# A change to a kernel

A Trainium2 kernel in raw Bass. Each change is traced through the code before it is run; then its result is given, and at the end why.

## The inputs

From the reference program:

~~~python
D_MODEL = 2048
BATCH = 1
SEQ = 256
DEPTH = 2
CHUNK = 64
N_A = max(1, DEPTH // 2)
N_B = DEPTH - N_A
EPS = 1e-6
PLE_DIM = 256
D_FF = 4 * D_MODEL
SSM_EXPAND = 2
D_INNER = SSM_EXPAND * D_MODEL
SSM_HEADDIM = 64
SSM_HEADS = D_INNER // SSM_HEADDIM
SSM_GROUPS = 8
SSM_STATE = 128
CONV_W = 4
GN = SSM_GROUPS * SSM_STATE
CONV_DIM = D_INNER + 2 * GN
IN_PROJ_DIM = D_INNER + CONV_DIM + SSM_HEADS
MLA_HEADS = 16
QK_NOPE = 128
QK_ROPE = 64
QK_HEAD = QK_NOPE + QK_ROPE
V_HEAD = 128
Q_LORA = 512
KV_LORA = 512
ROPE_THETA = 10000.0
Q_BLOCK = 128
kernel_name = 'yoco_mamba2_mla_hybrid'
~~~

The reference program's inputs, by name, type and shape:

~~~text
x: float32 [1, 256, 2048]
p: float32 [2, 1, 256, 256]
positions: int32 [1, 256]
ln_mix: float32 [2, 2048]
ln_mlp: float32 [2, 2048]
mlp_w1: float32 [2, 2048, 8192]
mlp_w2: float32 [2, 8192, 2048]
ple_norm: float32 [2, 2048]
ple_gate_w: float32 [2, 2048, 2048]
ple_proj_w: float32 [2, 256, 2048]
ssm_in_w: float32 [1, 2048, 10304]
ssm_conv_w: float32 [1, 4, 6144]
ssm_conv_b: float32 [1, 6144]
ssm_dt_bias: float32 [1, 64]
ssm_a_log: float32 [1, 64]
ssm_d: float32 [1, 64]
ssm_norm: float32 [1, 4096]
ssm_out_w: float32 [1, 4096, 2048]
kv_in_norm: float32 [2048]
w_dkv: float32 [2048, 512]
ckv_norm: float32 [512]
w_kr: float32 [2048, 64]
w_uk: float32 [512, 2048]
w_uv: float32 [512, 2048]
k_nope_norm: float32 [128]
k_rope_norm: float32 [64]
w_dq: float32 [1, 2048, 512]
cq_norm: float32 [1, 512]
w_uq: float32 [1, 512, 3072]
q_nope_norm: float32 [1, 128]
q_rope_norm: float32 [1, 64]
mla_out_w: float32 [1, 2048, 2048]
~~~

## The kernel

This version passes the check below. Parts that the changes do not touch are left out, as marked.

~~~python
import math
from contextlib import ExitStack, contextmanager
import numpy as np
import concourse.bass as bass
from concourse import mybir
F32, F32R, BF16, I32 = mybir.dt.float32, mybir.dt.float32r, mybir.dt.bfloat16, mybir.dt.int32
ALU, ACT, AX = mybir.AluOpType, mybir.ActivationFunctionType, mybir.AxisListType
P = 128
TOK, NT = 256, 2
D = 2048
KT = D // P
D_FF = 4 * D
PLE = 256
EPS = 1e-6
D_INNER, HEADS, HDIM, GROUPS, STATE, CONV_W = 2 * D, 64, 64, 8, 128, 4
# ... lines 16 to 21 left out
MH, NOPE, ROPE, VH, LORA = 16, 128, 64, 128, 512
QH = NOPE + ROPE
HALF = ROPE // 2
QUADS, QUAD = 4, 4
THETA = 10000.0
SCALE = float(QH) ** -0.5
NB = D // 512
RAW, SPL = 8, 4
# ... lines 30 to 42 left out
class Walk:
# ... lines 44 to 49 left out
    def tick(self, name):
        k = self.k.get(name, 0)
        self.k[name] = k + 1
        return k
    def now(self, name, less=0):
        return self.at(name, self.k.get(name, 0) - less)
# ... lines 56 to 79 left out
def trunk_kernel(nc, x, p, positions, ln_mix, ln_mlp, mlp_w1, mlp_w2, ple_norm, ple_gate_w, ple_proj_w,
# ... lines 81 to 84 left out
    with ctx:
# ... lines 86 to 91 left out
        xa = sb("xa_hi", [P, KT, TOK], F32R), sb("xa_lo", [P, KT, TOK], F32R)
        ya = sb("ya_hi", [P, KT, TOK], F32R), sb("ya_lo", [P, KT, TOK], F32R)
        raw = sb("raw", [P, RAW, 2, 512])
        w_hi, w_lo = sb("w_hi", [P, SPL, 2, 512], F32R), sb("w_lo", [P, SPL, 2, 512], F32R)
        pt = sb("pt_hi", [P, 2, TOK], F32R), sb("pt_lo", [P, 2, TOK], F32R)
        ident, upper = sb("ident", [P, P]), sb("upper", [P, P])
# ... lines 98 to 101 left out
        hq = sb("hq", [P, 10, HEADS])
        cos, sin = sb("cos", [P, NT, HALF]), sb("sin", [P, NT, HALF])
        ssq, rstd = sb("ssq", [P, 6, NT, NB]), sb("rstd", [P, 6, NT])
        power = sb("power", [P, 6, 16])
        r_sb, sq_sb, tmp = sb("r_sb", [P, NT, 512]), sb("sq_sb", [P, NT, 512]), sb("tmp", [P, 4, TOK])
# ... lines 107 to 121 left out
        bct = part(2, GROUPS, TOK)
        late = at[0]
# ... lines 124 to 126 left out
        bg, cbo = part(2, TOK), part(P)
        hqg, gng, gcv, ysum, yroot = part(10, GH), part(4), part(5, 4), part(NT), part(NT)
        xs_t = r_sb[:, :, :].rearrange("p t n -> p (t n)").rearrange("p (a b) -> p a b", a=4)
# ... lines 130 to 135 left out
        at[0] = late
        pad = [part(NT, HEADS) for _ in range(4)]
# ... lines 138 to 140 left out
        qf, sqf = part(NT, QUAD * QH), part(NT, QUAD * QH)
        q8, sq8 = (v.rearrange("p t n -> p (t n)").rearrange("p (n d) -> p n d", d=QH) for v in (qf, sqf))
        ktm, vtm = part(NT, 512), part(NT, 512)
        k_t, q_t = (v[:, :, :].rearrange("p t n -> p (t n)").rearrange("p (a b) -> p a b", a=QUAD)
                    for v in (r_sb, sq_sb))
        qr_t = tmp[:, :, :]
        qrp, kr_t = part(NT * QUAD, P), part(TOK)
# ... lines 148 to 153 stand in the diff
        tp = ctx.enter_context(nc.psum_tensor("tp", [P, 4, TOK], F32))
        mid = [ctx.enter_context(nc.psum_tensor(f"mid{n}", [P, 512], F32)) for n in range(2)]
# ... lines 156 to 161 stand in the diff
        first_tmp = (tmp[:, :, :], k_t, q_t, tmp[:, :, :])
        s_raw = [sem(f"loaded{n}") for n in range(RAW)]
        S = {n: sem(n) for n in (
            "hi",
            "lo",
            "used",
# ... lines 168 to 172 left out
            "Tp",
            "r",
            "sq",
            "hadd",
            "sums",
# ... lines 178 to 183 stand in the diff
            "gc",
            "c0",
            "cv",
            "si",
            "gp",
# ... lines 189 to 194 left out
            "mm",
# ... lines 196 to 198 left out
            "ys",
            "yr",
            "yn",
            "Tyt",
            "pj",
            "gs",
            "outd",
            "ev",
            "csq",
            "crs",
            "cn",
            "Tkr",
            "krt",
            "hs",
            "st", "qrs",
            "qn", "kn",
# ... lines 215 to 229 left out
        def narrow(v):
            return v.rearrange("p k n -> p (k n)").rearrange("p (k n) -> p k n", n=64)
        @block.sync
        def _(sp):
            w = Walk(sp)
            def load(view, dst=lambda v: v):
                g = w.tick("G")
                if g >= RAW:
                    sp.wait_ge(S["lo"], w.at("G", g - RAW + 1))
                sp.dma_start(dst(raw[:, g % RAW]), view).then_inc(s_raw[g % RAW], 16)
            def unit(weight, cols, r0=0):
                v = row_tiles(weight)
                for k in range(KT // 2):
                    load(v[:, bass.ds(r0 + 2 * k, 2), cols])
            def rows4(weight, r0):
                v = row_tiles(weight)
                for n in range(NB):
# ... lines 247 to 266 left out
            load(row_tiles(in_w)[:, :, COL_DT:COL_DT + HEADS], narrow)
# ... lines 268 to 324 left out
        def _(pool):
            w = Walk(pool)
            def own(ins):
                ins.then_inc(S["po"], 1)
                w.tick("po")
                pool.wait_ge(S["po"], w.now("po"))
# ... lines 331 to 356 left out
            def stream_root(n):
                pool.wait_ge(S["sums"], (n + 1) * NB)
# ... lines 359 to 361 left out
                root(rstd[:, n], D, rstd[:, n]).then_inc(S["rs"], 1)
# ... lines 363 to 366 left out
            with w.rounds(GROUPS, {"po": 2}) as i:
                pool.wait_ge(S["cv"], i + 4)
                pool.tensor_copy(gcv, taps_t[:, :, bass.ds(i * 4, 4)]).then_inc(S["gc"], 1)
                pool.wait_ge(S["tm"], i + NB)
# ... lines 371 to 382 left out
            root(small[:, 4:6], ROPE, small[:, 10:12]).then_inc(S["crs"], 1)
# ... lines 384 to 386 left out
            with w.rounds(QUADS, {"po": 10}) as i:
# ... lines 388 to 401 left out
                pool.tensor_tensor(qrp4[:, :, :, HALF:ROPE], qrp4[:, :, :, HALF:ROPE], a, ALU.add)\
# ... lines 403 to 406 left out
            for n in range(NB):
                pool.wait_ge(S["hadd"], HADDS - NB + 1 + n)
                pool.dma_start(o[:, :, c512(512 * n)], h[:, :, c512(512 * n)]).then_inc(S["outd"], 16)
            pool.wait_ge(S["outd"], 16 * NB)
        @block.scalar
        def _(act):
            w = Walk(act)
            def own(ins):
                ins.then_inc(S["ac"], 1)
                w.tick("ac")
                act.wait_ge(S["ac"], w.now("ac"))
            def split(cols=512):
                g = w.tick("G")
                act.wait_ge(s_raw[g % RAW], w.at("G", g, RAW) * 16 + 16)
                if g >= SPL:
                    act.wait_ge(S["used"], w.at("G", g - SPL + 1))
                act.activation(w_hi[:, g % SPL, :, 0:cols], raw[:, g % RAW, :, 0:cols], ACT.Copy)\
                    .then_inc(S["hi"], 1)
            def unit(jobs=None, halves=8, cols=512):
                before = w.k.get("G", 0)
                for n in range(halves):
                    split(cols)
                    for job in (jobs or {}).get(n, ()):
                        job(before)
            def take(dst, pair, signal, func=ACT.Copy, n=None, late=0, root=None):
                def job(before):
                    act.wait_ge(S["used"], w.at("G", before + late))
                    for t in range(NT):
                        scale = 1.0 if n is None else rstd[:, n, t:t + 1]
                        last = act.activation(dst(t), acc[pair][t][:, 0:dst(t).free_size()], func, scale=scale)
                    w.tick(signal)
                    last.then_inc(S[signal], 1)
                return job
            def act_hi(dst, src=None, event=None):
                def job(before=None):
                    name = event or "tm"
                    act.wait_ge(S[name], w.at(name, w.tick(name) + 1))
                    w.tick("ahi")
                    act.activation(dst, tmp[:, :, :] if src is None else src, ACT.Copy)\
                        .then_inc(S["ahi"], 1)
                return job
            def squares(src, dst, signal):
# ... lines 449 to 451 left out
                w.busy["junk"] = signal, w.tick(signal) + 1
                for t in range(NT):
                    last = act.activation(junk[:, t, 0:src(t).free_size()], src(t), ACT.Square, accum_out=dst(t))
                last.then_inc(S[signal], 1)
            def sums(n, blk, event="hadd"):
                def job(before=None):
                    if event == "hadd":
                        act.wait_ge(S["hadd"], w.at("hadd", w.tick("hadd") + 1))
                    squares(lambda t: h[:, t, c512(512 * blk)], lambda t: ssq[:, n, t, blk:blk + 1], "sums")
                return job
            def tiles(dst, blk):
                return dst[0][:, 4 * blk:4 * blk + 4]
            for t in range(NT):
                act.dma_start(h[:, t], x[0, t * P:(t + 1) * P, :]).then_inc(S["xin"], 16)
            for n, v in enumerate((ssm_dt_bias[0], ssm_a_log[0], ssm_d[0], q_rope_norm[0], k_rope_norm)):
                act.dma_start(bc[:, n], v.partition_broadcast(P)).then_inc(S["loads"], 16)
            act.dma_start(pos_i[:, :], positions[0].rearrange("(t p) -> p t", p=P),
                          allow_slow_non_contiguous=True).then_inc(S["loads"], 16)
# ... lines 470 to 478 stand in the diff
                act.activation(cos[:, :, :], turns, ACT.Sin).then_inc(S["rope"], 1)
                act.wait_ge(S["rs"], 1)
            def softplus(before):
                act.wait_ge(S["dt_x"], 1)
                act.activation(pad[1], pad[1], ACT.Exp)
                act.activation(bc[:, 1], bc[:, 1], ACT.Exp).then_inc(S["dt_e"], 1)
                act.wait_ge(S["dt_u"], 1)
                act.activation(pad[3], pad[2], ACT.Ln).then_inc(S["dt_ln"], 1)
            def weights(before):
                act.wait_ge(S["dt_w"], 1)
                act.activation(hq[:, WGT:WGT + 2], pad[0], ACT.Exp).then_inc(S["dt_exp"], 1)
            def rows_out(pair, after_x=False):
                rows = take(lambda t: r_sb[:, t], pair, "xr", n=0)
                def job(before):
                    if after_x:
                        act.wait_ge(S["Tb"], w.at("Tb", w.tick("Tb") + 1))
                    rows(before)
                return job
            def conv_first(taps):
                def job(before=None):
                    act.wait_ge(S["Tc"], w.at("Tc", w.tick("Tc") + 1))
                    if taps is gcv:
                        act.wait_ge(S["gc"], w.at("gc", w.tick("gc") + 1))
                    for j in range(4):
                        last = act.activation(tmp[:, j], tp[:, j], ACT.Identity,
                                              scale=taps[:, CONV_W - 1, j:j + 1],
                                              bias=taps[:, CONV_W, j:j + 1])
                    w.tick("c0")
                    last.then_inc(S["c0"], 1)
                return job
            def conv_silu(dst):
                def job(before=None):
                    act.wait_ge(S["cv"], w.at("cv", w.tick("cv") + 1))
                    w.tick("si")
                    act.activation(dst, tmp[:, :, :], ACT.Silu).then_inc(S["si"], 1)
                return job
            def decays(b):
                def job(before=None):
                    act.wait_ge(S["seg"], w.at("seg", w.tick("seg") + 1))
                    if b == 0:
                        act.wait_ge(S["gp"], w.at("gp", w.tick("gp") + 1))
                    for n in range(GH):
                        last = act.activation(dec[b][:, n], mid[n // 4][:, P * (n % 4):P * (n % 4) + P],
                                              ACT.Exp, bias=hqg[:, NCS + b, n:n + 1])
                    w.tick("ex")
                    last.then_inc(S["ex"], 1)
                return job
            def cb_between(before=None):
                act.wait_ge(S["Tcb"], w.at("Tcb", w.tick("Tcb") + 1))
                w.tick("off")
                act.activation(cbo, tflat[:, P:2 * P], ACT.Copy).then_inc(S["off"], 1)
            def y_sums(before=None):
                act.wait_ge(S["yg"], w.at("yg", w.tick("yg") + 1))
                squares(lambda t: sq_sb[:, t], lambda t: ysum[:, t:t + 1], "ys")
            gate_z = take(lambda t: sz[:, t], "A", "sz", func=ACT.Silu, n=0)
# ... lines 534 to 540 stand in the diff
                unit(conv_jobs("BA"[n % 2], static[:, :, 4 * n:4 * n + 4],
                               bct[:, n // 2, 4 * (n % 2):4 * (n % 2) + 4]))
            unit(conv_jobs("B", gcv, xs_t))
            unit({3: [gate_z], 5: [decays(0)], 7: [cb_between]})
            unit({0: [decays(1)], 4: [rows_out("B", True)],
                  7: [y_sums, act_hi(tiles(ya, 0)), conv_first(gcv), conv_silu(xs_t)]})
            with w.rounds(GROUPS - 2, SSD_ROUND):
                unit({3: [gate_z], 6: [decays(0)]})
                unit({0: [cb_between], 1: [decays(1)], 7: [y_sums]})
                unit({3: [act_hi(tiles(ya, 0))], 4: [rows_out("B", True)], 6: [conv_first(gcv)],
# ... lines 551 to 555 left out
            def mlp(layer, pp, first):
                n = 1 + 3 * layer
                src = tp[:, :, :]
                def middle(pair, j):
                    return {3: [take(lambda t: r_sb[:, t], pair, "r", ACT.Relu, n)],
                            5: [act_hi(tiles(ya, j), src, "Tu")]}
# ... lines 562 to 576 left out
            def gates(layer, pp):
                n = 2 + 3 * layer
                def product(j):
                    return take(lambda t: prj[:, t, c512(512 * j)], pp[j % 2], "pj", late=j + 1)
                def gate(j):
                    take_gate = take(lambda t: r_sb[:, t], pp[j % 2], "gs", ACT.Sigmoid, n)
                    def job(before):
                        if layer and j:
                            act.wait_ge(S["hadd"], w.at("hadd", w.tick("hadd") + 1))
                        take_gate(before)
# ... lines 587 to 598 left out
                    unit(jobs)
                if layer == 0:
                    unit({3: [gate(3)], 6: [sums(n + 1, 3), act_hi(tiles(ya, 3))]})
                else:
                    gate(3)(w.k["G"])
# ... lines 604 to 613 stand in the diff
            unit({0: [act_hi(tiles(xa, 0))], 2: [act_hi(tiles(xa, 1))],
                  3: [take_c(lambda t: r_sb[:, t], "B", 0)],
                  4: [act_hi(tiles(xa, 2))], 6: [act_hi(tiles(xa, 3))]})
            start = w.k["G"]
            split()
# ... lines 619 to 627 stand in the diff
                act.wait_ge(S["Tq"], w.at("Tq", w.tick("Tq") + 1))
                w.tick("qt")
                act.activation(dst, tp[:, :, :], ACT.Copy, scale=gain).then_inc(S["qt"], 1)
            def exps(j):
                act.wait_ge(S["mx"], w.at("mx", w.tick("mx") + 1))
                b = STAT + 8 * (j % 2)
                act.activation(prob[j % 2][:, 0:P], mid[j % 2][:, 0:P], ACT.Exp, scale=SCALE,
                               bias=small[:, b + 2:b + 3], accum_out=small[:, b + 4:b + 5])
                w.tick("pe")
                act.activation(prob[j % 2][:, P:3 * P], mid[j % 2][:, P:3 * P], ACT.Exp, scale=SCALE,
                               bias=small[:, b + 3:b + 4], accum_out=small[:, b + 5:b + 6])\
                    .then_inc(S["pe"], 1)
            def prob_copy():
                act.wait_ge(S["Tpt"], w.at("Tpt", w.tick("Tpt") + 1))
                w.tick("ptc")
                act.activation(prob_t, tflat[:, 0:3 * P], ACT.Copy).then_inc(S["ptc"], 1)
            def take_heads(start):
                jobs = (take(lambda t: qf[:, t, 0:512], "A", "ev", late=2),
                        take(lambda t: qf[:, t, 512:512 + Q2], "B", "ev", late=4),
                        take(lambda t: ktm[:, t], "A", "ev", late=6), take(lambda t: vtm[:, t], "B", "ev", late=8))
                qa, qb, keys, values = [lambda job=job: job(start) for job in jobs]
                def squared(job, dst, src):
                    def both():
                        job()
                        act.wait_ge(S["ev"], w.now("ev"))
                        w.tick("hs")
                        act.activation(dst, src, ACT.Square).then_inc(S["hs"], 1)
                    return both
                return qa, squared(qb, sqf, qf), squared(keys, ksq, ktm), values
            def attend(i, beside):
                def out_hi(j):
                    head = slice(i * QUAD + j, i * QUAD + j + 1) if isinstance(i, int) else \
                        bass.ds(i * QUAD + j, 1)
                    act_hi(ya[0][:, head], tflat[:, 512:512 + TOK], "To")()
# ... lines 662 to 672 left out
            split()
            split()
            qb()
            act.wait_ge(S["Tkr"], 1)
            act.activation(kr_t, tflat[:, 0:TOK], ACT.Copy).then_inc(S["krt"], 1)
            split()
            split()
            keys()
            values()
            split()
            split()
            short_split = lambda: split(Q2)
            with w.rounds(QUADS - 1, QUAD_ROUND) as i:
                qa, qb, keys, values = take_heads(w.k["G"] - 2)
                attend(i, {2: [short_split], 3: [short_split, split, qa], 4: [split], 5: [qb, split],
                           6: [keys], 9: [split], 14: [split, split]})
                values()
            attend(QUADS - 1, {1: [split], 2: [split], 3: [split], 4: [split], 5: [split],
                               7: [split], 8: [split], 10: [split], 11: [split], 13: [split]})
# ... lines 692 to 697 left out
        def _(dve):
            w = Walk(dve)
            def own(ins):
                ins.then_inc(S["dv"], 1)
                w.tick("dv")
                dve.wait_ge(S["dv"], w.now("dv"))
            def on(event, n=None):
                dve.wait_ge(S[event], w.at(event, w.tick(event) + 1))
            def signal(ins, event):
                w.tick(event)
                ins.then_inc(S[event], 1)
            def rest(cols=512):
                g = w.tick("G")
                dve.wait_ge(S["hi"], w.at("G", g + 1))
                dve.tensor_tensor(w_lo[:, g % SPL, :, 0:cols], raw[:, g % RAW, :, 0:cols],
                                  w_hi[:, g % SPL, :, 0:cols].bitcast(F32), ALU.subtract).then_inc(S["lo"], 1)
            def unit(jobs=None, halves=8, cols=512):
                before = w.k.get("G", 0)
                for n in range(halves):
                    rest(cols)
                    for job in (jobs or {}).get(n, ()):
                        job(before)
            def tiles(dst, blk):
                return dst[0][:, 4 * blk:4 * blk + 4], dst[1][:, 4 * blk:4 * blk + 4]
            def lo(dst, src=None):
                def job(before=None):
                    on("ahi")
                    signal(dve.tensor_tensor(dst[1], tmp[:, :, :] if src is None else src,
                                             dst[0].bitcast(F32), ALU.subtract), "act")
                return job
            def gain(col, event="Th"):
                def job(before=None):
                    on(event)
                    g = gng if col is None else vt[:, col:col + 4]
                    signal(dve.tensor_tensor(tmp[:, :, :], tp[:, :, :],
                                             g.unsqueeze(2).to_broadcast([P, 4, TOK]), ALU.mult), "tm")
                return job
            def add(pair, blk, late=0):
                def job(before):
                    dve.wait_ge(S["used"], w.at("G", before + late))
                    for t in range(NT):
                        v = h[:, t, c512(512 * blk)]
                        last = dve.tensor_tensor(v, acc[pair][t][:, :], v, ALU.add)
                    signal(last, "hadd")
                return job
            on("Tv")
            for n, cols in enumerate(V_ROWS):
                last = dve.tensor_copy(vt[:, P * n:P * n + cols], tbank[:, P * n:P * n + cols])
            last.then_inc(S["vt"], 1)
            dve.wait_ge(S["vt"], 1)
            def first_gain(blk):
                on("Th")
                if blk == NB - 1:
                    dve.wait_ge(S["act"], 1)
                for m, psum in enumerate(first_psum[blk]):
                    g = vt[:, V_MIX + 4 * blk + 2 * m:V_MIX + 4 * blk + 2 * m + 2]
                    last = dve.tensor_tensor(first_tmp[blk][:, 2 * m:2 * m + 2], psum,
                                             g.unsqueeze(2).to_broadcast([P, 2, TOK]), ALU.mult)
                signal(last, "tm")
            def first_lo(blk):
                lo(tiles(xa, blk), first_tmp[blk])()
# ... lines 759 to 762 left out
            def rope_angles(before):
# ... lines 764 to 773 left out
                for bits in (5, 14, 23, 34):
                    c = round(rest_of * 2 ** bits) / 2 ** bits
                    rest_of -= c
                    own(dve.scalar_tensor_tensor(ang, turns, -c, ang, ALU.mult, ALU.add))
                own(dve.tensor_scalar(ang, ang, PI_IN, -PI_IN, ALU.min, ALU.max))
                own(dve.scalar_tensor_tensor(turns, ang, -1.0, ang, ALU.mult, ALU.max))
# ... lines 780 to 788 stand in the diff
            def dt_log(before):
                dve.wait_ge(S["dt_e"], 1)
                own(dve.tensor_scalar(pad[2], pad[1], 1.0, None, ALU.add))
                dve.tensor_scalar(hq[:, WGT:WGT + 2], pad[2], -1.0, TINY, ALU.add, ALU.add).then_inc(S["dt_u"], 1)
                dve.wait_ge(S["dt_u"], 1)
                own(dve.reciprocal(hq[:, WGT:WGT + 2], hq[:, WGT:WGT + 2]))
                own(dve.tensor_tensor(pad[1], pad[1], hq[:, WGT:WGT + 2], ALU.mult))
                dve.wait_ge(S["dt_ln"], 1)
                own(dve.scalar_tensor_tensor(pad[1], pad[3], TINY, pad[1], ALU.add, ALU.mult))
                own(dve.scalar_tensor_tensor(hq[:, DT:DT + 2], pad[0], 0.0, pad[1], ALU.max, ALU.add))
                dve.scalar_tensor_tensor(hq[:, DA:DA + 2], hq[:, DT:DT + 2], -1.0,
                                         bc[:, 1].unsqueeze(1).to_broadcast([P, NT, HEADS]),
                                         ALU.mult, ALU.mult).then_inc(S["dt_a"], 1)
            def dt_sums(before):
                dve.wait_ge(S["Tcs"], 1)
                cs = tbank[:, 0:NT * HEADS].rearrange("p (t n) -> p t n", t=NT)
# ... lines 805 to 807 left out
                dve.tensor_tensor(pad[0][:, 0], tbank[:, 2 * HEADS:3 * HEADS], hq[:, NCS], ALU.add)
                dve.tensor_copy(pad[0][:, 1], cs[:, 1]).then_inc(S["dt_w"], 1)
            def conv_taps(taps, lags):
                def job(before=None):
                    if lags[0] == 1:
                        on("c0")
                    for d in lags:
                        for j in range(4):
                            v = tmp[:, j, d:TOK]
                            last = dve.scalar_tensor_tensor(v, tp[:, j, 0:TOK - d],
                                                            taps[:, CONV_W - 1 - d, j:j + 1], v,
                                                            ALU.mult, ALU.add)
                        if d < lags[-1]:
                            own(last)
                    if lags[-1] == CONV_W - 1:
                        signal(last, "cv")
                    else:
                        own(last)
# ... lines 826 to 828 left out
            def x_dt(before=None):
                on("gp")
                on("Tb")
                for t in range(NT):
                    v = ttok[:, t].rearrange("p (h d) -> p h d", h=GH)
                    last = dve.tensor_tensor(xdt[:, t], v, heads(v, DT + t), ALU.mult)
# ... lines 835 to 837 left out
            def decay_cb(b):
                def job(before=None):
                    on("ex")
                    if b == 0:
                        on("off")
                    v = tflat[:, 2 * P * b:2 * P * b + P].unsqueeze(1).to_broadcast([P, GH, P])
                    last = dve.tensor_tensor(dec[b], v, dec[b], ALU.mult)
                    if b == 1:
                        signal(last, "mm")
                return job
            def y_gate(before=None):
                on("Ty")
                dve.tensor_tensor(carried, tbank.rearrange("p (h d) -> p h d", h=GH),
                                  heads(carried, WGT + 1), ALU.mult)
                for t in range(NT):
                    last = dve.tensor_tensor(sq_sb[:, t], mid[t][:, :], sq_sb[:, t], ALU.add)
# ... lines 854 to 909 left out
                    def job(before):
                        on("gs")
                        if j == 0:
                            dve.wait_ge(S["pj"], 4 * layer + 4)
                        own(dve.tensor_tensor(r_sb[:, :, :], r_sb[:, :, :], prj[:, :, c512(512 * j)], ALU.mult))
                        v = h[:, :, c512(512 * j)]
                        signal(dve.tensor_tensor(v, v, r_sb[:, :, :], ALU.add), "hadd")
# ... lines 917 to 940 left out
            def normal_cq(before):
                normalised(r_sb, 6, 1).then_inc(S["cn"], 1)
# ... lines 943 to 970 left out
            rotate(two(krp), two(kr_tm), cos[:, :, :], sin[:, :, :], pad_a, pad_b).then_inc(S["cn"], 1)
# ... lines 972 to 989 left out
            def attend(i, beside):
# ... lines 991 to 996 left out
                def probabilities(j):
                    on("pe")
# ... lines 999 to 1003 left out
                def out_lo(j):
                    head = slice(i * QUAD + j, i * QUAD + j + 1) if isinstance(i, int) else \
                        bass.ds(i * QUAD + j, 1)
                    lo((ya[0][:, head], ya[1][:, head]), tflat[:, 512:512 + TOK].unsqueeze(1))()
# ... lines 1008 to 1031 left out
            unit({3: [add("A", 0, 2)]}, halves=QUAD)
            unit({1: [add("B", 1)], 3: [gain(V_MLP + 16)], 4: [lo(tiles(xa, 0))],
                  6: [gain(V_MLP + 20)], 7: [lo(tiles(xa, 1))]})
            unit({3: [add("A", 2)], 5: [gain(V_MLP + 24)], 6: [lo(tiles(xa, 2))]})
            mlp(1, "AB", {3: [add("B", 3)], 5: [gain(V_MLP + 28)], 6: [lo(tiles(xa, 3))]})
            gates(1, "AB")
        @block.tensor
        def _(pe):
            w = Walk(pe)
            def hold(banks, event):
                for b in banks:
                    if b in w.busy:
                        name, k = w.busy[b]
                        pe.wait_ge(S[name], w.at(name, k))
                k = w.tick(event) + 1
                for b in banks:
                    w.busy[b] = event, k
            def on(event):
                pe.wait_ge(S[event], w.at(event + "'", w.tick(event + "'") + 1))
            def chunk(x, tile, pair, first, last, cols=512, view=None, k_n=2, signal=True):
                g = w.tick("G")
                pe.wait_ge(S["lo"], w.at("G", g + 1))
                hi, lo_ = w_hi[:, g % SPL], w_lo[:, g % SPL]
                if view:
                    hi, lo_ = view(hi), view(lo_)
                for k in range(k_n):
                    for t in range(NT):
                        rows = slice(t * P, t * P + P)
                        dst = acc[pair][t][:, 0:cols]
                        xh, xl = x[0][:, tile + k, rows], x[1][:, tile + k, rows]
                        wh, wl = hi[:, k, 0:cols], lo_[:, k, 0:cols]
                        pe.matmul(dst, xh, wh, start=first and k == 0, stop=False)
# ... lines 1064 to 1069 stand in the diff
                    if need and n % 2 == 0:
                        pe.wait_ge(S["act"], w.at("act", need[n // 2]))
                    chunk(x, 2 * n, pair, n == 0, n == 7)
                    for job in (jobs or {}).get(n, ()):
                        job()
            def flip(src, per, n, m):
                for j in range(n):
                    for t in range(m):
                        last = pe.transpose(per(j, t), src(j, t), ident[:, :])
# ... lines 1079 to 1081 left out
            def turn_h(blk, updates):
                def job():
                    if updates:
                        pe.wait_ge(S["hadd"], updates)
                    hold("T", "act")
                    flip(lambda j, t: h[:, t, 512 * blk + P * j:512 * blk + P * j + P], feature, 4, NT)\
                        .then_inc(S["Th"], 1)
# ... lines 1089 to 1091 left out
            hold("T", "vt")
            for n, cols in enumerate(V_ROWS):
                last = pe.transpose(tbank[:, n * P:n * P + cols], vrows[0:cols, n], ident[0:cols, 0:cols])
            last.then_inc(S["Tv"], 1)
            pe.wait_ge(S["xin"], 16 * NT)
            for blk in range(NB):
                if blk == 0:
                    hold("T", "act")
                else:
                    w.skip("act")
# ... lines 1102 to 1110 stand in the diff
                for t in range(NT):
                    pe.matmul(tbank[:, t * HEADS:(t + 1) * HEADS], upper[:, :], hq[:, DA + t], start=True, stop=True)
                pe.matmul(tbank[:, NT * HEADS:(NT + 1) * HEADS], upper[:, P - 1:P].to_broadcast([P, P]),
                          hq[:, DA], start=True, stop=True).then_inc(S["Tcs"], 1)
            def turn_rows():
                on("xr")
                hold("T", "cv")
                flip(lambda j, t: r_sb[:, t, P * j:P * j + P], feature, 4, NT).then_inc(S["Tc"], 1)
            def turn_back():
                on("si")
                hold("T", "xd")
                flip(lambda j, t: xs_t[:, j, t * P:t * P + P], lambda j, t: ttok[:, t, P * j:P * j + P], 4, NT)\
                    .then_inc(S["Tb"], 1)
            def exponents(b):
                def job():
                    if b == 0:
                        on("gp")
                    hold("M", "ex")
                    for m in range(2):
                        pe.matmul(mid[m][:, :], identb[:, :], maskb[:, :].unsqueeze(1).to_broadcast([P, 4, P]),
                                  start=True, stop=False)
                        for n in range(4):
                            a = hqg[:, DA + b, 4 * m + n:4 * m + n + 1].to_broadcast([P, P])
                            last = pe.matmul(mid[m][:, n * P:n * P + P], a, upper[:, :], start=False, stop=n == 3)
                    last.then_inc(S["seg"], 1)
                return job
            def c_b():
                hold("T", "mm")
                pe.matmul(tflat[:, 0:TOK], bg[:, 0, 0:P], bg[:, 1, :], start=True, stop=True)
                pe.matmul(tflat[:, TOK:TOK + P], bg[:, 0, P:TOK], bg[:, 1, P:TOK], start=True, stop=True)\
                    .then_inc(S["Tcb"], 1)
            def y_products():
                hold(("T", "M"), "yg")
# ... lines 1144 to 1147 left out
                pe.matmul(tbank, cbo, xw.rearrange("p h d -> p (h d)"), start=True, stop=True)\
                    .then_inc(S["Ty"], 1)
            def turn_y():
                on("yn")
                hold("T", "act")
                flip(lambda j, t: sq_sb[:, t, P * j:P * j + P], feature, 4, NT).then_inc(S["Tyt"], 1)
            def out_piece(jobs, pairs):
                pe.wait_ge(S["act"], w.now("act"))
                for n in range(NB):
                    hold(pairs[n % 2], "hadd")
                    for k in range(2):
                        chunk(ya, 2 * k, pairs[n % 2], k == 0, k == 1)
# ... lines 1160 to 1166 stand in the diff
            w.skip("si'", 4)
            unit(xa, "A", "sz", {1: [turn_rows]})
            unit(xa, "B", "xr", {0: [turn_back], 1: [exponents(0)], 3: [c_b], 4: [exponents(1)], 7: [y_products]})
            unit(xa, "A", "sz", {4: [turn_y], 6: [turn_rows]})
            with w.rounds(GROUPS - 2, SSD_ROUND):
                out_piece({1: [turn_back], 2: [exponents(0)], 4: [c_b], 5: [exponents(1)]}, "BA")
                unit(xa, "B", "xr", {0: [y_products], 6: [turn_y]})
                unit(xa, "A", "sz", {2: [turn_rows]})
# ... lines 1175 to 1179 left out
            def mlp(layer, pp, last_turn):
                def turn_middle():
                    on("sq")
                    hold("T", "act")
                    flip(lambda j, t: sq_sb[:, t, P * j:P * j + P], feature, 4, NT).then_inc(S["Tu"], 1)
                def turn_p():
                    pe.wait_ge(S["pin"], 16 * (layer + 1))
                    hold("T", "act")
# ... lines 1188 to 1205 left out
                for n in range(NB):
                    hold(pp[n % 2], "pj")
                    chunk(pt, 0, pp[n % 2], True, True)
# ... lines 1209 to 1214 left out
                w.skip("hadd", NB)
                return base
            base = mlp(0, "BA", turn_h(3, 32))
            unit(ya, "B", "ev", {2: [turn_h(3, base + 8)], 4: [turn_h(0, 0)], 6: [turn_h(1, 0)]}, needs(3))
            def turn_c(n):
                def job():
                    src = (r_sb, sq_sb)[n]
                    pe.wait_ge(S["cn"], n + 1)
                    hold("T", "act")
# ... lines 1224 to 1231 stand in the diff
                                                           (xa, "A", 4, 512), (xa, "B", 4, 512))):
                    for k in range(2):
                        if k == 0:
                            hold(pair, "ev")
                        chunk(x, tile + 2 * k, pair, k == 0, k == 1, cols)
                        yield
            def fill(chunks, n=1):
                for _ in range(n):
                    next(chunks)
            chunks = heads()
# ... lines 1242 to 1248 stand in the diff
            hold("T", "krt")
            flip(lambda j, t: krp[:, t], lambda j, t: tflat[:, t * P:t * P + P], 1, NT).then_inc(S["Tkr"], 1)
            fill(chunks, 3)
            pe.wait_ge(S["krt"], 1)
            def attend(chunks, plan):
                plan, taken_out = iter(plan), w.k["ev"]
                def beside():
                    fill(chunks, next(plan))
# ... lines 1257 to 1259 left out
                for src, event in ((q4[:, :, :, 0:NOPE], "qn"), (r4, "qrot"), (k4, "kn")):
                    on(event)
                    hold("TU", "qt")
                    flip(lambda j, t: src[:, t, j], feature, QUAD, NT).then_inc(S["Tq"], 1)
                    beside()
                def scores(j):
                    if j >= 2:
                        pe.wait_ge(S["pe"], w.now("pe", 1 - j))
                    if j == 0:
                        pe.wait_ge(S["qt"], w.now("qt"))
# ... lines 1270 to 1276 left out
                def turn_probabilities(j):
                    on("pn")
                    hold("T", "ptc")
                    for n in range(3):
                        last = pe.transpose(tflat[:, n * P:n * P + P], prob[j % 2][:, n * P:n * P + P], ident[:, :])
                    last.then_inc(S["Tpt"], 1)
                def weigh(j):
                    if j == 0:
                        pe.wait_ge(S["ev"], w.at("ev", taken_out))
                    pe.wait_ge(S["ptc"], w.now("ptc"))
                    hold("U", "act")
                    v = [vtm[:, t, j * VH:(j + 1) * VH] for t in range(NT)]
                    o = tflat[:, 512:512 + TOK]
                    pe.matmul(o, v[0], prob_t[:, 0:TOK], start=True, stop=False)
                    pe.matmul(o[:, P:TOK], v[1], prob_t[:, TOK:3 * P], start=False, stop=True)\
# ... lines 1292 to 1304 left out
                w.busy["T"] = w.busy["U"]
            w.busy["T"] = w.busy["U"] = "act", w.k["act"]
            with w.rounds(QUADS - 1, QUAD_ROUND):
                attend(heads(), (1, 1, 1, 1, 1, 1, 1, 0, 0, 1))
            def out_rows(tiles):
                for pair in "AB":
                    if tiles[0] == 0:
                        hold(pair, "hadd")
                    for k in tiles:
                        chunk(ya, k, pair, k == 0, k == KT - 2)
# ... lines 1315 to 1338 left out
~~~

## The check

Each version is built for the chip and then run in the instruction-level simulator with its race detector on. The run must end, and the outputs must be finite and agree with the reference within bounds. A version can fail by a data race, a semaphore race, a deadlock, NaN or inf, wrong values, a read of memory that it has not written, or a refusal by the build. The simulator fills memory that was never written with NaN and refuses most reads of bytes that still belong to an earlier tile.

## Change 1, to the kernel above

~~~diff
--- before.py
+++ after.py
@@ -148,6 +148,7 @@
         prob = [part(3 * P), part(3 * P)]
         prob_t = part(3 * P)
         kr_tm, krp = part(NT, ROPE), part(NT, P)
+        krow_t = sqf[0:ROPE, 0, 0:TOK]
         ksq = part(NT, 512)
         bank = [ctx.enter_context(nc.psum_tensor(f"acc{n}", [P, 512], F32)) for n in range(4)]
         acc = {"A": bank[0:2], "B": bank[2:4]}
@@ -156,6 +157,7 @@
         tflat = tp[:, :, :].rearrange("p a b -> p (a b)")
         ttok = tflat.rearrange("p (t n) -> p t n", t=NT)
         tbank = tflat[:, 0:512]
+        dt_t = r_sb[0:HEADS, 0, 0:TOK]
         pairs = lambda v: v[:, :].rearrange("p (a b) -> p a b", a=2)
         first_psum = ((tp[:, 0:2], tp[:, 2:4]), (pairs(mid[0]), pairs(mid[1])),
                       (pairs(bank[2]), pairs(bank[3])), (pairs(bank[0]), pairs(bank[1])))
@@ -178,6 +180,8 @@
             "rs",
             "dv", "ac", "po",
             "setup", "vec", "loads", "xin", "pin", "Tv", "vt", "rope_arg", "rope",
+            "nt",
+            "Tn",
             "dt_x", "dt_e", "dt_u", "dt_ln", "dt_a", "Tcs", "dt_w", "dt_exp",
             "xr",
             "Tc",
@@ -470,9 +474,14 @@
             act.wait_ge(S["xin"], 16 * NT)
             for blk in range(NB):
                 act_hi(tiles(xa, blk), first_tmp[blk])()
+            split()
             for blk in range(NB):
                 sums(0, blk, None)()
-            split()
+            def take_narrow(dst, pair, late=1):
+                def job(before):
+                    act.wait_ge(S["used"], before + late)
+                    act.activation(dst, acc[pair][0][0:HEADS, 0:TOK], ACT.Copy).then_inc(S["nt"], 1)
+                return job
             def rope_sines(before):
                 act.wait_ge(S["rope_arg"], 1)
                 act.activation(sin[:, :, :], ang, ACT.Sin)
@@ -534,7 +543,7 @@
             def conv_jobs(pair, taps, dst):
                 return {3: [rows_out(pair)], 5: [conv_first(taps)], 7: [conv_silu(dst)]}
             static = taps_t[:, :, D_INNER // P:]
-            unit({3: [rope_sines], 5: [softplus]})
+            unit({2: [take_narrow(dt_t, "A", 0)], 3: [rope_sines], 5: [softplus]})
             for n in range(4):
                 if n == 1:
                     weights(None)
@@ -604,10 +613,18 @@
             mlp(0, "BA", {1: [sums(1, 1), act_hi(tiles(xa, 1))], 3: [sums(1, 2), act_hi(tiles(xa, 2))],
                           5: [sums(1, 3), act_hi(tiles(xa, 3))]})
             gates(0, "BA")
-            def take_c(dst, pair, col, late=0):
+            def take_c(dst, pair, col):
                 def job(before):
                     act.wait_ge(S["rs"], 4)
-                    take(dst, pair, "ev", n=3, late=late)(before)
+                    if pair:
+                        take(dst, pair, "ev", n=3)(before)
+                    else:
+                        act.wait_ge(S["Tn"], 2)
+                        for t in range(NT):
+                            last = act.activation(dst(t), tbank[:, t * ROPE:(t + 1) * ROPE], ACT.Copy,
+                                                  scale=rstd[:, 3, t:t + 1])
+                        w.tick("ev")
+                        last.then_inc(S["ev"], 1)
                     act.wait_ge(S["ev"], w.now("ev"))
                     squares(dst, lambda t: small[:, col + t:col + t + 1], "csq")
                 return job
@@ -619,9 +636,10 @@
             act_hi(tiles(ya, 3))()
             split()
             take_c(lambda t: sq_sb[:, t], "A", 2)(start)
+            take_narrow(krow_t, "B")(start)
             split()
             split(Q2)
-            take_c(lambda t: kr_tm[:, t], "B", 4, late=1)(start)
+            take_c(lambda t: kr_tm[:, t], None, 4)(start)
             split(Q2)
             act_hi(tiles(xa, 1))()
             def copied(dst, gain):
@@ -780,9 +798,9 @@
                 dve.tensor_scalar(turns, turns, -1.0, math.pi / 2, ALU.mult, ALU.add).then_inc(S["rope_arg"], 1)
             def dt_row(before):
                 dve.wait_ge(S["rs"], 1)
-                dve.wait_ge(S["used"], 1)
+                dve.wait_ge(S["Tn"], 1)
                 for t in range(NT):
-                    last = dve.scalar_tensor_tensor(pad[0][:, t], acc["A"][t][:, 0:HEADS], rstd[:, 0, t:t + 1],
+                    last = dve.scalar_tensor_tensor(pad[0][:, t], tbank[:, t * HEADS:(t + 1) * HEADS], rstd[:, 0, t:t + 1],
                                                     bc[:, 0], ALU.mult, ALU.add)
                 own(last)
                 dve.scalar_tensor_tensor(pad[1], pad[0], -1.0, pad[0], ALU.mult, ALU.min).then_inc(S["dt_x"], 1)
@@ -1064,6 +1082,26 @@
                         pe.matmul(dst, xh, wl, start=False, stop=False)
                         mm = pe.matmul(dst, xl, wh, start=False, stop=last and k == k_n - 1)
                 mm.then_inc(S["used"], 1)
+            def narrow_chunk(x, pair, need=0):
+                hold(pair, "nt")
+                g = w.tick("G")
+                pe.wait_ge(S["lo"], g + 1)
+                hi, lo_ = narrow(w_hi[:, g % SPL]), narrow(w_lo[:, g % SPL])
+                dst = acc[pair][0][0:HEADS, 0:TOK]
+                for k in range(KT):
+                    if need and k % 4 == 0:
+                        pe.wait_ge(S["act"], need + k // 4)
+                    pe.matmul(dst, hi[:, k], x[0][:, k], start=k == 0, stop=False)
+                    pe.matmul(dst, lo_[:, k], x[0][:, k], start=False, stop=False)
+                    mm = pe.matmul(dst, hi[:, k], x[1][:, k], start=False, stop=k == KT - 1)
+                mm.then_inc(S["used"], 1)
+            def turn_narrow(src, event):
+                on("nt")
+                hold("T", event)
+                for t in range(NT):
+                    last = pe.transpose(tbank[:, t * HEADS:(t + 1) * HEADS], src[:, t * P:t * P + P],
+                                        ident[0:HEADS, 0:HEADS])
+                last.then_inc(S["Tn"], 1)
             def unit(x, pair, event, jobs=None, need=None):
                 hold(pair, event)
                 for n in range(8):
@@ -1102,9 +1140,7 @@
                 src = lambda j, t: h[:, t, 512 * blk + P * j:512 * blk + P * j + P]
                 dst = lambda j, t: first_psum[blk][j // 2][:, j % 2, t * P:t * P + P]
                 flip(src, dst, 4, NT).then_inc(S["Th"], 1)
-            pe.wait_ge(S["act"], NB)
-            hold("A", "dt_x")
-            chunk(xa, 0, "A", True, True, HEADS, narrow, KT)
+            narrow_chunk(xa, "A", 1)
             def cumulative():
                 pe.wait_ge(S["dt_a"], 1)
                 hold("T", "dt_w")
@@ -1160,7 +1196,7 @@
                         for job in jobs.get(2 * n + k, ()):
                             job()
             pe.wait_ge(S["setup"], 2)
-            unit(xa, "B", "xr")
+            unit(xa, "B", "xr", {1: [lambda: turn_narrow(dt_t, "dt_x")]})
             for n in range(3):
                 unit(xa, "AB"[n % 2], "xr", {0: [cumulative], 1: [turn_rows]} if n == 0 else {1: [turn_rows]})
             unit(xa, "B", "xr", {1: [turn_rows]})
@@ -1224,8 +1260,7 @@
                     flip(lambda j, t: src[:, t, P * j:P * j + P], feature, 4, NT).then_inc(S["Th"], 1)
                 return job
             unit(xa, "A", "ev", {0: [turn_h(2, 0)], 2: [turn_h(3, 0)], 6: [turn_c(0)]}, needs(2))
-            hold("B", "ev")
-            chunk(xa, 0, "B", True, True, ROPE, narrow, KT)
+            narrow_chunk(xa, "B")
             pe.wait_ge(S["act"], w.k["act"])
             def heads(jobs=None):
                 for n, (x, pair, tile, cols) in enumerate(((ya, "A", 12, 512), (ya, "B", 12, Q2),
@@ -1242,7 +1277,9 @@
             fill(chunks)
             turn_c(1)()
             c_kv = w.k["act"]
-            fill(chunks, 3)
+            fill(chunks)
+            turn_narrow(krow_t, "ev")
+            fill(chunks, 2)
             pe.wait_ge(S["act"], c_kv)
             fill(chunks)
             pe.wait_ge(S["cn"], 3)
~~~

### Trace

1. The hunks in order.
- `krow_t = sqf[0:ROPE, 0, 0:TOK]` and `dt_t = r_sb[0:HEADS, 0, 0:TOK]` are [64, 256] views of existing buffers.
- Semaphores `nt` and `Tn` are new.
- ACT: the first `split()` moves ahead of the four `sums`, and `take_narrow` is new (bank 0 of a pair to SBUF). It is called at half 2 of the first unit.
- ACT: `take_c` with pair `None` reads `tbank` after `Tn` reaches 2. `take_narrow(krow_t, "B")(start)` is added.
- DVE: `dt_row` waits on `Tn` and reads `tbank`.
- PE: `narrow_chunk` makes the weights stationary, with a [64, 256] output. `turn_narrow` transposes into `tbank`. The first goes after half 1 of the first B unit, the second between two fills of `heads`.

2. Shapes. `narrow` turns [P, 2, 512] into [P, 16, 64], so `hi[:, k]` is [128, 64] and `x[0][:, k]` is [128, 256]. The product is [64, 256] in one bank, 1 KiB per partition. All three split products are present: hi·hi, lo·hi, hi·lo. The transposes take [64, 128] with `ident[0:64, 0:64]` and give [128, 64], the same form as the `vrows` transposes. This closes.

3. Does the first `narrow_chunk` overwrite bank 0 too early? The old `pe.wait_ge(S["act"], NB)` is gone, and `need=1` gives only `act` >= 1 at k=0. Bank 0 also holds `first_psum[3]`, which `first_gain(3)` reads. However, PE waits `lo` >= 1, whose `rest` waits `hi` >= 1. The `split()` that raises `hi` follows `act_hi(tiles(xa, 3), ...)` on ACT, which waits for the fourth `tm`. That `tm` is signalled by the last instruction of `first_gain(3)`. The bank is free before the matmul.

4. Are the `xa` tiles ready? At k = 0, 4, 8, 12 PE waits `act` >= 1, 2, 3, 4, and block b is complete at `act` = b+1. This closes.

5. Is `dt_t` safe? It overlays `r_sb`, which is `first_tmp[1]`. ACT writes it after `used` >= 1 (`before` = 1, late 0), which follows `act` >= 4, so the ACT and DVE reads of block 1 have ended. The next write, `rows_out` of the following unit, waits `used` >= 9. That comes after the transposes, because PE matmuls complete in program order, as the Trainium skill's TensorE page states. This closes.

6. The first turn. PE issues chunks g=1 and g=2, then waits `nt` >= 1. ACT reaches `take_narrow` after splitting g=1, 2, 3, all below `SPL` = 4, so no split waits on `used`. `hold("T", "dt_x")` finds T at ("act", 1), already met. DVE waits `Tn` >= 1, reads `tbank`, and raises `dt_x`. `cumulative` holds T and waits for that. No cycle here.

7. The second use: tick counts of `ev`. PE formerly ticked 1 (B unit), 2 (A unit), 3 (narrow), then 4 to 7 in `heads`, counting from this region's start. Now the first fill's `hold("A", "ev")` takes 3, `turn_narrow` takes 4 for T, then B 5, A 6, B 7. ACT raises `take_c(None)` as 3 and the first head job on A as 4. Bank A is therefore recorded one too low. Can chunk 5 of `heads` overwrite bank A before `qa` reads it? The ACT lines 662 to 672 that place `qa` are left out. Splits s to s+4 are printed before them and four more after them, up to `keys` and `values`, which fits eight `heads` chunks with `qa` before split s+5. PE's `lo` wait for s+5 then follows `qa` on ACT's FIFO. No failure is established here.

8. Order of waits around the second turn. PE, with s the narrow index:
- `narrow_chunk(xa, "B")` (s)
- `pe.wait_ge(S["act"], w.k["act"])`
- `fill` (s+1)
- `turn_c(1)()`
- `c_kv = w.k["act"]`
- `fill` (s+2)
- `turn_narrow(krow_t, "ev")`
- `fill(chunks, 2)`

ACT:
- `split()` (s)
- `act_hi(tiles(ya, 3))()`
- `split()` (s+1)
- `take_c(..., "A", 2)`
- `take_narrow(krow_t, "B")(start)`
- `split()` (s+2)
- `split(Q2)` (s+3)
- `take_c(lambda t: kr_tm[:, t], None, 4)(start)`
- `split(Q2)` (s+4)
- `act_hi(tiles(xa, 1))()`

9. What does `hold("T", "ev")` wait for? `turn_c` contains `hold("T", "act")`, so after `turn_c(1)` the record is T = ("act", c_kv). `turn_narrow` therefore waits for `act` >= c_kv before its transposes, and only then raises `Tn` to 2.

10. Who raises `act` to c_kv? Each `act` step is one DVE `lo`, which begins with `on("ahi")`, and each `ahi` is one ACT `act_hi`. The turns pair off in order: `turn_h(0)` to `turn_h(3)` with the four `xa` jobs of the preceding ACT unit, `turn_c(0)` with `act_hi(tiles(ya, 3))`, and `turn_c(1)` with `act_hi(tiles(xa, 1))`. The consumers agree: `heads` reads `ya` from tile 12 = 4·3 and `xa` from tile 4 = 4·1. So the c_kv-th `act` needs `act_hi(tiles(xa, 1))()`.

11. ACT stands before that call at `take_c(None)`, in `act.wait_ge(S["Tn"], 2)`. `Tn` is 1 from the dt turn. PE needs `act` >= c_kv to raise it, `act` needs the later `act_hi` on ACT, and ACT needs `Tn` >= 2. Could another increment help? `Tn` is raised only in `turn_narrow`, and no printed path raises `act` without `ahi`. Before the change the k-rope take waited only on `used`, so ACT went on to `act_hi`, and PE waited for c_kv only after three fills. The cycle is closed on every schedule.

12. `krow_t` in `sqf` is written before the stop. A remaining reader of that area is not visible in the printed lines, and no earlier fault follows.

13. Weighing. The first half (dt) is ordered through `tm`, `hi` and `lo`. The low bank-A count is covered by the split order and would be met later anyway. The certain fault is the three-way cycle: PE at `hold("T", "ev")`, the DVE `lo` that needs `ahi`, ACT at `Tn` >= 2. The run should stop with engines waiting on each other.

Verdict before the run: it deadlocks (chance of passing: 3 in 100).

### Result

The version deadlocked.

~~~text
DeadlockException: Deadlock detected!
simulate(): machine quiescent with 17 timeline(s) still parked — deadlock:
  core 0 I-11974: parked on SemWait { wait: SyncWait { sync_type: semaphore, id: 112, ant_name: Some("act"), wait_mode: sem_ge_imm, wait_value: Some(47), wait_reg: None }, receive_overhead_ns: 29 }
  core 0 I-15453: parked on SemWait { wait: SyncWait { sync_type: semaphore, id: 109, ant_name: Some("lo"), wait_mode: sem_ge_reg, wait_value: None, wait_reg: Some("SP_tmp_1247") }, receive_overhead_ns: 0 }
  core 0 I-2269: parked on SemWait { wait: SyncWait { sync_type: semaphore, id: 169, ant_name: Some("csq"), wait_mode: sem_ge_imm, wait_value: Some(3), wait_reg: None }, receive_overhead_ns: 35 }
  core 0 I-3911: parked on SemWait { wait: SyncWait { sync_type: semaphore, id: 135, ant_name: Some("Tn"), wait_mode: sem_ge_imm, wait_value: Some(2), wait_reg: None }, receive_overhead_ns: 8 }
[cut]
~~~

## Trying a fix

Steps 9 to 11 found it: `act` >= 47 is `turn_narrow`'s `hold("T", "ev")`, and `Tn` >= 2 is `take_c(None)`. `csq` >= 3 waits behind them; the message is cut. Turning before `heads` also mends step 7's `ev` counts: T 3, A 4.

~~~diff
--- before.py
+++ after.py
@@ -1263,4 +1263,5 @@
             narrow_chunk(xa, "B")
             pe.wait_ge(S["act"], w.k["act"])
+            turn_narrow(krow_t, "ev")
             def heads(jobs=None):
                 for n, (x, pair, tile, cols) in enumerate(((ya, "A", 12, 512), (ya, "B", 12, Q2),
@@ -1278,7 +1279,5 @@
             turn_c(1)()
             c_kv = w.k["act"]
-            fill(chunks)
-            turn_narrow(krow_t, "ev")
-            fill(chunks, 2)
+            fill(chunks, 3)
             pe.wait_ge(S["act"], c_kv)
             fill(chunks)
~~~

T is then held only by `turn_c(0)`, whose `act` PE has awaited. `nt` >= 2 needs no `heads` chunk, and the splits up to s+4 need `used` only through the narrow chunk. `turn_c(1)` now waits for `ev` 3, the take that `Tn` releases, so no printed cycle remains. The risks are a left-out reader of the bytes under `krow_t`, the left-out DVE order, and a later fault that the stop hid. Chance of passing: 82 in 100.

The patched version passed the check.

The run confirms that no engine is left parked and that the outputs agree; the patched version was not run on a chip. The patch cures the fault and keeps the change. It gives up an overlap: PE waits for `nt` >= 2 before any `heads` chunk, where the change put two chunks ahead of that wait. The two hunks are one move, so the corrected `ev` counts were not tested apart from it.

## Why change 1 failed

The rule is in the code: engines with in-order queues must not wait in a ring, and a bank's booking is freed only by the event that it names. Before the change the k-rope take read its accumulator bank, so it waited for no turn of T, and ACT could go on to `act_hi(tiles(xa, 1))()`. A chip would hang too, since these are real semaphore waits.

The trace in hindsight. The forecast was right. Steps 8 to 11 decided it: the issue order, T's record at c_kv, and ACT standing at `Tn` >= 2 before the needed `act_hi`.

Step 11's "waited only on `used`" is false: the old take also had `act.wait_ge(S["rs"], 4)`. The cycle is unaffected.

Step 7 correctly found bank A booked one `ev` too low, but its dismissal rested on the left-out placement of `qa`; the failing run stopped earlier and did not test it. It missed that T's booking at `ev` 4 is wrong as well, since the take raises the third. In the patched version the turn precedes the first hold of `heads`, so T is booked at 3 and bank A at 4, in the order in which ACT raises them. Step 12 left readers of the area under `krow_t` open; the patched version's run met no fault there.

To carry over. When a PSUM turn is inserted between other turns of one bank, follow the bank's last booking to the instruction that releases it, and on through every wait which that release needs. Check that none of the instructions on the way stands, in its engine's order, behind a wait for the new turn. Here DVE issues the release, and the `act_hi` that it needs stands behind such a wait on ACT.
